# A change to a kernel

A Trainium2 kernel in Tile. Each change is traced through the code before it is run; then its result is given, and at the end why.

## The inputs

From the reference program:

~~~python
D_MODEL = 1024
BATCH = 1
SEQ = 2048
DEPTH = 2
DEC_BATCH = 8
DEC_SEQ = 4
PAST_LEN = 16384
PAGE_SIZE = 128
N_MIXERS = 2
N_CHUNK_LAYERS = (DEPTH + 1) // 2
N_SSM_LAYERS = DEPTH // 2
CHUNK = 128
EXP_A = 2 * D_MODEL
N_GROUPS_A = 8
GROUP_DIM_A = EXP_A // N_GROUPS_A
EXP_B = D_MODEL
SSM_GROUP = 16
N_GROUPS_B = EXP_B // SSM_GROUP
STATE_P = 64
DT_MIN = 1e-3
DT_MAX = 1e-1
EPS = 1e-6
kernel_name = "hybrid_chunk_gmlp_s5_decode_step"
_drawn_inputs = setup_inputs
def setup_inputs(seed: int = 0) -> dict:
    key = jax.random.key(seed)
    ks = jax.random.split(key, 28)
    f32 = jnp.float32
    nrm = lambda k, s, sc: jax.random.normal(k, s, f32) * sc
    na, nb = N_CHUNK_LAYERS, N_SSM_LAYERS
    n_idx = jnp.arange(STATE_P, dtype=f32)
    return {
        "x_prompt": nrm(ks[0], (BATCH, SEQ, D_MODEL), 1.0),
        "x_sample": nrm(ks[1], (DEC_BATCH, DEC_SEQ, D_MODEL), 1.0),
        "state_ssm_re": nrm(ks[2], (nb, DEC_BATCH, N_GROUPS_B, STATE_P), 0.3),
        "state_ssm_im": nrm(ks[3], (nb, DEC_BATCH, N_GROUPS_B, STATE_P), 0.3),
        "norm_pre": 1.0 + nrm(ks[4], (DEPTH, D_MODEL), 0.02),
        "norm_post": 1.0 + nrm(ks[5], (DEPTH, D_MODEL), 0.02),
        "w_in_a": nrm(ks[6], (na, D_MODEL, 3 * EXP_A), D_MODEL ** -0.5),
        "ln_v_g": 1.0 + nrm(ks[7], (na, EXP_A), 0.02),
        "ln_v_b": nrm(ks[8], (na, EXP_A), 0.01),
        "w_s": nrm(ks[9], (na, N_GROUPS_A, CHUNK, CHUNK), CHUNK ** -0.5),
        "b_s": 1.0 + nrm(ks[10], (na, N_GROUPS_A, CHUNK), 0.1),
        "w_out_a": nrm(ks[11], (na, EXP_A, D_MODEL), EXP_A ** -0.5),
        "w_in_b": nrm(ks[12], (nb, D_MODEL, 2 * EXP_B), D_MODEL ** -0.5),
        "a_re": -0.5 + nrm(ks[13], (nb, N_GROUPS_B, STATE_P), 0.01),
        "a_im": jnp.pi * n_idx + nrm(ks[14], (nb, N_GROUPS_B, STATE_P), 0.01),
        "log_dt": jax.random.uniform(ks[15], (nb, N_GROUPS_B), f32, math.log(DT_MIN), math.log(DT_MAX)),
        "b_re": nrm(ks[16], (nb, N_GROUPS_B, STATE_P, SSM_GROUP), (2 * SSM_GROUP) ** -0.5),
        "b_im": nrm(ks[17], (nb, N_GROUPS_B, STATE_P, SSM_GROUP), (2 * SSM_GROUP) ** -0.5),
        "c_re": nrm(ks[18], (nb, N_GROUPS_B, SSM_GROUP, STATE_P), (2 * STATE_P) ** -0.5),
        "c_im": nrm(ks[19], (nb, N_GROUPS_B, SSM_GROUP, STATE_P), (2 * STATE_P) ** -0.5),
        "d_skip": nrm(ks[20], (nb, EXP_B), 1.0),
        "w_glu1": nrm(ks[21], (nb, EXP_B, EXP_B), EXP_B ** -0.5),
        "b_glu1": nrm(ks[22], (nb, EXP_B), 0.01),
        "w_glu2": nrm(ks[23], (nb, EXP_B, EXP_B), EXP_B ** -0.5),
        "b_glu2": nrm(ks[24], (nb, EXP_B), 0.01),
        "w_out_b": nrm(ks[25], (nb, EXP_B, D_MODEL), EXP_B ** -0.5),
    }
def setup_inputs(seed=0):
    import zlib
    import numpy as np
    out = dict(_drawn_inputs(seed))
    spreads = {}
    factors = {'ln_v_g': 8.027, 'ln_v_b': 16.198, 'a_re': 14.847, 'b_glu1': 6.123, 'b_glu2': 21.65}
    for name, (base, spread) in spreads.items():
        noise = np.random.default_rng([zlib.crc32(name.encode()), seed]).standard_normal(out[name].shape)
        drawn = base * np.exp(spread * noise) if base else spread * noise
        out[name] = __import__('jax').numpy.asarray(drawn.astype(out[name].dtype))
    for name, factor in factors.items():
        out[name] = (out[name] * factor).astype(out[name].dtype)
    return out
~~~

## The kernel

This version passes the check below. Parts that the changes do not touch are left out, as marked.

~~~python
from contextlib import ExitStack, contextmanager
import numpy as np
import concourse.bass as bass
import concourse.tile as tile
from concourse import mybir
F32 = mybir.dt.float32
F32R = mybir.dt.float32r
I32 = mybir.dt.int32
AF = mybir.ActivationFunctionType
ALU = mybir.AluOpType
PSUM = bass.MemoryType.PSUM
MUL, ADD, SUB = ALU.mult, ALU.add, ALU.subtract
D = 1024
EXP = 2048
NB = 4
TB = 512
NS = 32
TX = TB + NS
AL = 512
TXP = 640
# ... lines 21 to 25 left out
J = L // 2
KO = (0, 4, 1, 5, 2, 6, 3, 7)
EPS = 1e-6
class Trunk:
    def __init__(self, tc, I, O):
        self.tc, self.nc, self.I, self.O = tc, tc.nc, I, O
        self.ctx = ExitStack()
        self.stk = None
        self.pin = False
        self.prez = []
    def pool(self, name, bufs=1, **kw):
        return self.tc.tile_pool(name=name, bufs=bufs, reuse_waits="tile", **kw)
# ... lines 38 to 42 left out
    def bank(self):
        return self.ps.tile([128, 512], F32, tag="mm", name="mm", bufs=8 - self.na)
    def aux(self):
        return self.ps.tile([128, 512], F32, tag="aux", name="aux", bufs=self.na)
    def mm(self, out, lhsT, rhs, start, stop):
        self.nc.tensor.matmul(out, lhsT, rhs, start=start, stop=stop)
    def mm3(self, out, a, b, first, last):
        self.mm(out, a[0], b[0], first, False)
        self.mm(out, a[0], b[1], False, False)
        self.mm(out, a[1], b[0], False, last)
    def split(self, hi, lo, src, e=None):
        self.nc.scalar.copy(hi, src)
        return (e or self.nc.vector).tensor_tensor(lo, src, hi.bitcast(F32), SUB)
# ... lines 56 to 63 left out
        st = self.wst.tile([128, n], F32, tag="wst", name="wst")
# ... lines 65 to 67 left out
        hi = pool.tile([128, n], F32R, tag="whi", name="whi", align_bytes=AL)
        lo = pool.tile([128, n], F32R, tag="wlo", name="wlo", align_bytes=AL)
        self.lastv = self.split(hi, lo, st)
        return hi.rearrange(pat, **kw), lo.rearrange(pat, **kw)
    def behind(self):
        return self.tc.issue_after(self.lastv.ins)
    def later(self, out, src):
        with self.tc.issue_after(self.last.ins):
            self.nc.sync.dma_start(out, src)
# ... lines 77 to 82 left out
        for _ in range(3):
# ... lines 84 to 93 left out
        for src in srcs:
# ... lines 95 to 98 left out
    def prep(self, xs, P, gbc, hn, col, stk=None):
# ... lines 100 to 102 left out
        ms = self.sm.tile([128, 4], F32, tag="ms", name="ms")[:P, :n]
        for i, x in enumerate(xs):
            for h in range(2):
                j = self.xp.tile([128, 512], mybir.dt.bfloat16, tag="junk", name="junk", bufs=1)[:P]
# ... lines 107 to 127 left out
    def evac(self, o, h, bk, st):
        self.nc.scalar.copy(o[:, h * 512:h * 512 + 512], bk)
        self.nc.vector.bn_stats(st[:, h], bk)
    def post(self, os, sts, P, gbc, res, dst, fast=False, sq=False):
        nc = self.nc
        n = len(os)
        mv = self.sm.tile([128, 4, 2], F32, tag="mv", name="mv")[:P, :n]
        ms = self.sm.tile([128, 4], F32, tag="ms", name="ms")[:P, :n]
        xs = []
        for i in range(n):
            x = self.xp.tile([128, D], F32, tag="x", name="xr")[:P]
            self.later(x, res[i])
            xs.append(x)
            if not sq:
                nc.vector.bn_aggr(mv[:, i], sts[i])
        if sq:
            nc.vector.tensor_tensor(ms, sts[:, 0], sts[:, 1], ADD)
            nc.vector.tensor_scalar(ms, ms, 1.0 / D, None, MUL)
        else:
            nc.vector.tensor_tensor(ms, mv[:, :, 0], mv[:, :, 0], MUL)
            nc.vector.tensor_tensor(ms, ms, mv[:, :, 1], ADD)
        rs = self.rstd(ms, P, n)
        for i, o in enumerate(os):
            nc.vector.scalar_tensor_tensor(o, o, rs[:, i:i + 1], gbc[:P], MUL, MUL)
            (nc.vector if fast else nc.gpsimd).tensor_tensor(xs[i], xs[i], o, ADD)
            (nc.scalar if fast == 1 else nc.gpsimd).dma_start(dst[i], xs[i])
            yield
    def consts(self):
        nc, I = self.nc, self.I
# ... lines 157 to 160 left out
        nc, I = self.nc, self.I
# ... lines 162 to 173 left out
        g = c.tile([128, D], F32, tag="gpost", name="gpost")
        self.later(g, self.I["gpost"][i:i + 1, :].to_broadcast([128, D]))
        return g
    def consts_a2(self, c, tmp):
        nc, I = self.nc, self.I
        self.gpost = self.load_gpost(c, 0)
# ... lines 180 to 184 left out
        for nm, P in (("p", 128), ("s", NS)):
# ... lines 186 to 193 left out
            bs = tmp.tile([128, 8, 128], F32, tag="x", name="bsbc")[:, :, :P]
# ... lines 195 to 197 left out
            for h0 in range(0, 8, hs):
                b = self.aux()
                self.mm(b[:, :hs * P], self.one, ws[:, h0:h0 + hs, :].rearrange("p h t -> p (h t)"), True, True)
                for h in range(h0, h0 + hs):
                    for e in range(2):
                        db = 2 * h + e
# ... lines 204 to 207 left out
    def mm_sample(self, out, st, w, first, last):
        self.mm(out, st, w[0], first, False)
        self.mm(out, st, w[1], False, last)
    def fold_sample(self, dst, b):
        nc = self.nc
        nc.scalar.copy(dst, b[32:64, :])
        nc.vector.tensor_tensor(dst, dst, b[0:32, :], ADD)
    def v_phase(self, b, hn, hook=None, uhook=None):
        nc, I = self.nc, self.I
        smp = b == NB - 1
        self.vq = []
        st = self.sm.tile([128, 4, 4, 6], F32, tag="vst", name="vst")
        if smp:
            self.vs = self.smp.tile([128, EXP], F32, name="vs")
            nc.gpsimd.memset(self.vs, 0.0)
            sts = self.smp.tile([NS, 4, 6], F32, name="vsts")
        for n in range(4):
            bk = [self.bank() for _ in range(4 + smp)]
            for kp in range(4):
# ... lines 227 to 229 left out
                for kk in range(2):
                    k = kp * 2 + kk
                    wk = (w[0][:, kk], w[1][:, kk])
# ... lines 233 to 256 left out
        mv = self.sm.tile([128, 4, 2], F32, tag="vmv", name="vmv")
# ... lines 258 to 263 left out
        self.vst = (mv, rs)
        self.norm_v(0)
    def cv_out(self, h):
        nc, I = self.nc, self.I
        c = slice(h * D, h * D + D)
        cv = self.xp.tile([128, D], F32, tag="x", name="cv")[:NS]
        for op, r in ((MUL, "lngr"), (ADD, "lnbr")):
            gb = self.xp.tile([128, D], F32, tag="x", name="gb")[:NS]
            nc.gpsimd.dma_start(gb, I[r][:, c].to_broadcast([NS, D]))
            nc.vector.tensor_tensor(cv, self.vs[:NS, c] if op == MUL else cv, gb, op)
        nc.gpsimd.dma_start(self.O["cv"][:, c], cv)
    def norm_v(self, n):
        mv, rs = self.vst
        for i in range(4):
            v = self.vq[n][:, i]
            self.nc.vector.tensor_scalar(v, v, mv[:, i, 0:1], rs[:, i:i + 1], SUB, MUL)
    def cols(self, b):
        return [(0, TB)] if b < NB - 1 else [(0, 256), (256, TX - 256)]
    def fmajor(self, w, hn, cols, ks=range(8)):
        bk = [self.bank() for _ in cols]
        for k in ks:
            for (c, n), o in zip(cols, bk):
                self.mm3(o[:, :n], (w[0][:, k], w[1][:, k]),
                         (hn[:, 0, k, c:c + n], hn[:, 1, k, c:c + n]), k == ks[0], k == ks[-1])
        return bk
    def spill(self, b, q):
        with self.tc.issue_after(self.last.ins):
            self.nc.sync.dma_start(self.gat[b // 2][4 * q:4 * q + 4].rearrange("k p x -> p k x"),
                                   self.gq[q][:, :, :TB])
    def spill_sum(self, b, k):
        t = self.gs.tile([128, 512], F32, tag="gs", name="gd", align_bytes=AL)
        g = lambda k: self.gq[k // 4][:, k % 4, :TB]
        with self.behind():
# ... lines 297 to 314 stand in the diff
        hi = pool.tile([128, 1024], F32R, tag="whi", name="whi", align_bytes=AL)
        lo = pool.tile([128, 1024], F32R, tag="wlo", name="wlo", align_bytes=AL)
        self.nc.sync.dma_start(hi.bitcast(F32), src[:, 0])
        self.last = self.nc.sync.dma_start(lo.bitcast(F32), src[:, 1])
        return [x.rearrange("p (a b) -> p a b", a=2) for x in (hi, lo)]
    def uz_phase(self, b, hn, hook=None):
        nc, I = self.nc, self.I
        smp = b == NB - 1
        cols = self.cols(b)
        self.gq = []
        for db in range(16):
            if hook:
                hook(db)
            if b % 2 == 0 and db in (6, 10, 14):
# ... lines 329 to 335 stand in the diff
            gt = self.gq[-1][:, db % 4]
            wu = self.weight(I["wuz"][db, :, 0], (8, 128))
            u = self.fmajor(wu, hn, cols)
            wz = self.weight(I["wuz"][db, :, 1], (8, 128))
            z = self.fmajor(wz, hn, cols)
            a = self.tmp.tile([128, TX], F32, tag="a", name="a")
# ... lines 342 to 344 left out
            vq = self.vq[db // 4]
            if db % 4 == 1 and db < 12:
                self.norm_v(db // 4 + 1)
            if smp and db in (2, 4):
                self.cv_out(db // 2 - 1)
            d0 = (db % 4) * 128
            s = self.bank()
            for i in range(4):
                self.mm(s[:, i * 128:i * 128 + 128], vq[:, i, d0:d0 + 128], self.wsp[:, db // 2], True, True)
            s3 = s.rearrange("p (i t) -> p i t", i=4)
            g3 = gt[:, 0:TB].rearrange("p (i t) -> p i t", i=4)
            R = self.Rp[:, db:db + 1, :].to_broadcast([128, 4, 128])
            nc.vector.scalar_tensor_tensor(g3, s3, self.lng[:, db:db + 1], R, MUL, ADD)
            n = TB
            if smp:
                s2 = self.bank()[:, :NS]
                self.mm(s2, self.vs[:, db * 128:db * 128 + 128], self.wss[:, db // 2], True, True)
                nc.vector.scalar_tensor_tensor(gt[:, TB:TX], s2, self.lng[:, db:db + 1], self.Rs[:, db], MUL, ADD)
                n = TX
            nc.vector.tensor_tensor(gt[:, :n], gt[:, :n], a[:, :n], MUL)
            if b == 0 and db > 3:
                self.cpow(db - 4)
            elif b == 1:
                n = 12 + db + db // 4
# ... lines 369 to 371 left out
            elif b == 2:
                if db == 0:
                    tb2 = self.tc.tile_pool(name="tb2", bufs=2, reuse_waits="tile")
                    p2 = tb2.__enter__()
                if db % 2 == 0:
                    self.bpow(p2, db // 2)
                if db == 15:
                    tb2.__exit__(None, None, None)
    def tmajor(self, nk, src, smp, wsrc, emit, last=False, hook=None):
        for h in range(2):
            bk = [self.bank() for _ in range(4 + smp)]
            inner = last and h == 1
            ws = []
            for kp in range(nk // 2):
                if hook:
                    hook(h * (nk // 2) + kp)
                w = self.weight(wsrc[h, kp], (2, 512))
                ws += [(w[0][:, kk], w[1][:, kk]) for kk in range(2)]
                if not inner:
                    for k in (2 * kp, 2 * kp + 1):
                        s, ss = src(k)
                        f, l = k == 0, k == nk - 1
                        for i in range(4):
                            c = slice(i * 128, i * 128 + 128)
                            self.mm3(bk[i], (s[:, 0, c], s[:, 1, c]), ws[k], f, l)
                        if smp:
                            self.mm_sample(bk[4][:64, :], ss, ws[k], f, l)
            if inner:
                if smp:
                    for k in range(nk):
                        self.mm_sample(bk[4][:64, :], src(k)[1], ws[k], k == 0, k == nk - 1)
                    emit(h, bk[4], 4)
                for i in range(4):
                    c = slice(i * 128, i * 128 + 128)
                    for k in range(nk):
                        s = src(k)[0]
                        self.mm3(bk[i], (s[:, 0, c], s[:, 1, c]), ws[k], k == 0, k == nk - 1)
                    emit(h, bk[i], i)
# ... lines 410 to 424 stand in the diff
                t, kp, c = held
                b11, b12, b22, b21 = (t[:, i] for i in range(4))
                with self.behind():
                    v.tensor_tensor(b11, b12, b11, SUB)
# ... lines 429 to 435 stand in the diff
        nc, I = self.nc, self.I
        v = nc.vector
        smp = s == 1
        oc = self.oc = self.tc.tile_pool(name="oc", bufs=2, reuse_waits="tile")
        p = oc.__enter__()
        top = [self.vg.tile([128, 2, D], F32, tag="vg", name="oq", align_bytes=AL) for _ in range(2)]
        bot = [p.tile([128, 2, D], F32, tag="oq", name="oq") for _ in range(2)]
        T, B = ([o[i // 2][:, i % 2] for i in range(4)] for o in (top, bot))
        if smp:
            os_ = self.xp.tile([128, D], F32, tag="x", name="os")[:NS]
        sts = self.sm.tile([128, 4, 4, 6], F32, tag="vst", name="ost")[:, 0].rearrange("p i x -> p (i x)")
        sts = sts[:, 0:16].rearrange("p (h i) -> p h i", h=2)
        if smp:
            st_s = self.sm.tile([128, 2, 6], F32, tag="ost4", name="ost")
        pend = []
        def squares():
            for r, h, i, x in pend:
                j = self.xp.tile([128, 512], mybir.dt.bfloat16, tag="junk", name="junk", bufs=1)
                nc.scalar.activation(j, x, AF.Square, accum_out=sts[:, h, 4 * r + i:4 * r + i + 1])
            pend.clear()
        c0, c1 = slice(0, 512), slice(512, 1024)
        gq = self.gq
        g = lambda k, c=slice(0, TB): gq[k // 4][:, k % 4, c]
        sc = slice(TB, TX)
        def even(k, src=None):
            t = p.tile([128, 512], F32, tag="ge", name="ge", bufs=4)
            self.later(t, (self.gat if src is None else src)[s][k])
            return t
        def s3(k):
            t = even(k)
            v.tensor_tensor(t, t, g(k), SUB)
            v.tensor_tensor(g(k), g(k), g(k + 8), ADD)
            return t
        def s2(k):
            t = even(k)
            v.tensor_tensor(t, g(k), t, SUB)
            return t
        def s4(k):
            t = even(k, self.gsd)
            v.tensor_tensor(t, t, g(k), SUB)
            return t
        def ssum(k):
            t = self.tmp.tile([128, TX], F32, tag="a", name="a")[:, :NS]
            v.tensor_tensor(t, g(k, sc), g(k + 8, sc), ADD)
            return t
        def fold(b):
            t = self.tmp.tile([128, TX], F32, tag="a", name="a")[:NS, :512]
            self.fold_sample(t, b)
            return t
        def out(i, pr, bk):
            st = lambda r, h, x: pend.append((r, h, i, x))
            t0, t1, b0, b1 = T[i][:, c0], T[i][:, c1], B[i][:, c0], B[i][:, c1]
            if pr == 1:
                nc.scalar.copy(t0, bk)
            elif pr == 6:
                v.tensor_tensor(t1, bk, t0, ADD)
                v.tensor_tensor(b1, bk, b1, ADD)
                v.tensor_tensor(b0, b1, b0, SUB)
                st(1, 0, b0)
            elif pr == 2:
                v.tensor_tensor(t0, bk, t0, ADD)
                st(0, 0, t0)
            elif pr == 7:
                v.tensor_tensor(b1, bk, t0, ADD)
            elif pr == 5:
                v.tensor_tensor(b1, bk, b1, ADD)
                v.tensor_tensor(t1, bk, t1, ADD)
                st(1, 1, b1)
            elif pr == 3:
                v.tensor_tensor(t1, bk, t1, ADD)
                st(0, 1, t1)
            else:
                nc.scalar.copy(b0, bk)
        def out_s(pr, b):
            if pr == 1:
                self.fold_sample(os_[:, c0], b)
            elif pr == 2:
                v.tensor_tensor(os_[:, c0], os_[:, c0], fold(b), ADD)
                v.bn_stats(st_s[:NS, 0], os_[:, c0])
            elif pr == 7:
                self.fold_sample(os_[:, c1], b)
            else:
                v.tensor_tensor(os_[:, c1], fold(b), os_[:, c1], SUB)
                v.bn_stats(st_s[:NS, 1], os_[:, c1])
        low = lambda kp: I["woa"][0, kp]
        wt = lambda i: lambda kp: self.wsd[i, kp]
        plan = ((4, lambda k: g(k + 8), lambda kp: self.wtd[3, kp], None),
# ... lines 523 to 528 left out
        def rows(r, i0, i1, os):
            b = 2 * s + r
            return self.post(os[i0:i1], sts[:, :, 4 * r + i0:4 * r + i1], 128, self.gpost,
                             [I["xp"][b, i] for i in range(i0, i1)],
                             [self.x1c(b)[i] for i in range(i0, i1)], 1 if smp else 2, True)
        def low_rows():
            for i in (0, 2):
                yield from rows(1, i, i + 2, B)
        fl = low_rows()
        for n, (pr, a, wsrc, asmp) in enumerate(plan):
            asmp = asmp if smp else None
            bk = [self.bank() for _ in range(4)]
            bs = self.bank() if asmp else None
            for kp in range(4):
# ... lines 543 to 549 left out
                wk = [(w[0][:, kk], w[1][:, kk]) for kk in range(2)]
                ks = (2 * kp, 2 * kp + 1)
                ts = []
                for k in ks:
                    x = a(k)
                    t = self.gs.tile([128, 2, TB], F32R, tag="gs", name="gs", align_bytes=AL)
# ... lines 556 to 559 left out
                        u = p.tile([128, 2 * NS], F32R, tag="gss", name="gss", align_bytes=256)
# ... lines 561 to 564 left out
                def mm(i, k):
                    c, t = slice(i * 128, i * 128 + 128), ts[k % 2]
                    self.mm3(bk[i], (t[:, 0, c], t[:, 1, c]), wk[k % 2], k == 0, k == 7)
# ... lines 568 to 577 left out
        def fin():
            if smp:
                yield from self.post([os_], [st_s[:NS]], NS, self.gpost, [I["xs"]], [self.x1s])
            if smp:
                yield from fl
            yield from rows(0, 0, 4, T)
            if not smp:
                yield from fl
        return fin()
    def prep_jobs(self, b, src, srcs, gbc, pool, tag, step=2, w=None):
        hn = pool.tile([128, 2, 8, w or (TX if b == NB - 1 else TB)], F32R, tag=tag, name="hn",
                       align_bytes=AL if pool is self.hnp else 256)
# ... lines 590 to 595 left out
        I, held = self.I, []
# ... lines 597 to 614 left out
        for i, (_, f) in enumerate(jobs):
# ... lines 616 to 620 left out
    def layer_a(self):
        I = self.I
        with ExitStack() as s:
            ca = s.enter_context(self.pool("ca"))
            self.vg = s.enter_context(self.pool("vg", 6))
            self.xp = s.enter_context(self.pool("xp", 4))
            self.gs = s.enter_context(self.pool("gs", 3))
            self.tmp = s.enter_context(self.pool("tmp", 2))
            xs0 = self.prep_load([I["xp"][0, 0]], 128)
            self.consts_a(ca, self.xp)
            hn, jobs = self.prep_jobs(0, I["xp"][0], None, self.gpre, self.hnp, "hn", 1)
            self.pre = []
            for i, (load, rest) in enumerate(jobs):
                if i < 2:
                    self.pre.append(self.weight(I["wv"][0, i], (2, 512)))
                rest(load() if i else xs0)
            self.pin = True
            fin = None
            def vhook(n):
                if b == 2:
                    for _ in range((3, 3, 2, 0)[n]):
                        with self.behind():
                            next(fin)
# ... lines 644 to 651 left out
                        self.tables_zoh()
            for b in range(NB):
                if b % 2:
                    self.unhold(hn, held)
                    if b == 3:
                        smp = self.tc.tile_pool(name="smp", bufs=1, reuse_waits="tile")
                        self.smp = smp.__enter__()
# ... lines 659 to 668 stand in the diff
                    self.oc.__exit__(None, None, None)
                if b % 2 == 0:
                    held, jobs = self.prep_held(b + 1, hn)
                    gen = self.steps(jobs)
                    self.uz_phase(b, hn, lambda db: next(gen, None) if db in (8, 10, 12, 13) else None)
                    continue
                self.uz_phase(b, hn)
                if b == 1:
                    self.tb.__exit__(None, None, None)
                    hn, jobs = self.prep_jobs(2, I["xp"][2], None, self.gpre, self.hnp, "hn", 2, TX)
                else:
                    smp.__exit__(None, None, None)
                    g1 = self.load_gpre(ca, 1)
                    hn, jobs = self.prep_jobs(0, self.x1c(0), None, g1, self.hnp, "hn")
                gen = self.steps(jobs)
                fin = self.out_pair(b // 2, lambda i: next(gen, None) if i in (0, 3, 6) else None)
            for u in range(3):
                self.prez.append(self.weight(I["wib"][8 + u], (8, 128)))
                for _ in range((0, 2, 4)[u]):
                    with self.behind():
                        next(fin)
            next(fin, None)
            self.oc.__exit__(None, None, None)
            self.hn1 = [hn]
    def zoh(self, pool, P, lay, nsq):
        nc, I = self.nc, self.I
# ... lines 695 to 697 left out
        T = [ta[:, i] for i in range(16)] + [tb[:, i] for i in range(16)]
        ar, ai, dt, x, k, r, p, e, s, c, z, den, ki, od, sg, t = T[:16]
        ms = T[16]
# ... lines 701 to 764 left out
        sq = [(Ar, Ai)]
# ... lines 766 to 779 left out
    def tables_zoh(self):
        nc, I = self.nc, self.I
        v = nc.vector
        self.tb = self.tc.tile_pool(name="tb", bufs=1, reuse_waits="tile")
# ... lines 784 to 789 left out
        sq, (Fr, Fi), p = self.zoh(self.xp, 128, "s", 7)
        for t, lo in ((U, 1.0), (W, 0.0)):
            v.memset(t[0:64, 0], lo)
            v.memset(t[64:128, 0], 1.0 - lo)
        for n, (ar, ai) in zip((1, 2, 4, 8), sq):
            m = min(n, J + 1 - n)
            sc = self.xp.tile([128, 16, 64], F32, tag="x", name="tsc")[:, :m]
# ... lines 797 to 821 left out
    def tables_e(self):
        nc, v, e = self.nc, self.nc.vector, self.nc.gpsimd
        sq, (Fr, Fi), p = self.zoh(self.xp, 64, "g", 2)
        E = [self.xp.tile([128, 16, 64], F32, tag="x", name="tE")[:64, :J] for _ in range(2)]
# ... lines 826 to 828 left out
        for n, (ar, ai) in zip((1, 2, 4), sq):
            sc = sct[:, :n]
# ... lines 831 to 837 left out
        nc, I = self.nc, self.I
# ... lines 839 to 847 left out
            bs = tp.tile([128, 8, 16], F32, tag="bs", name="bs", bufs=2)
# ... lines 849 to 862 left out
        fb, gl = c // 4, g0 % 8
# ... lines 864 to 888 left out
        nc, I = self.nc, self.I
# ... lines 890 to 901 left out
        t = self.gs.tile([128, 512], F32, tag="gs", name="bt", align_bytes=AL)
# ... lines 903 to 937 left out
                        S = self.hnp.tile([128, 32, 2, CW + 1], F32, tag="hn", name="S",
                                          align_bytes=AL).rearrange("p g r c -> p r g c")
# ... lines 940 to 970 left out
    def relay(self, dst, o, c0, n):
        i0, ni = c0 // 128, n // 128
# ... lines 973 to 975 left out
    def xb_step(self, xf, fb, blocks):
        nc, I = self.nc, self.I
        b0, nb = blocks[0], len(blocks)
# ... lines 979 to 994 left out
        nc, I = self.nc, self.I
        for fb in fbs:
# ... lines 997 to 1012 left out
    def state_in(self, sp, S, u):
# ... lines 1014 to 1016 left out
        for gh in range(2):
# ... lines 1018 to 1020 left out
            B = sp.tile([128, 4, 128], F32, tag="B", name="Bi")
# ... lines 1022 to 1050 left out
    def scan(self, S, t):
        v = self.nc.vector
        t1, t2 = t[:, 0], t[:, 1]
        D = self.dc[3]
# ... lines 1055 to 1059 left out
    def s5_out(self, fp, opa, opb, S):
        nc, I = self.nc, self.I
# ... lines 1062 to 1064 left out
        for u in range(16):
# ... lines 1066 to 1068 left out
            T = opa.tile([128, 4, 128], F32, tag="T", name="T", bufs=3)
# ... lines 1070 to 1103 left out
            yield
    def finals(self, fp, opb, S):
        nc, I = self.nc, self.I
# ... lines 1107 to 1110 left out
        t = opb.tile([128, 2, 2, 4, 64], F32, tag="adv", name="ht", bufs=1)[:, 0, 0].rearrange("p g c -> p (g c)")
# ... lines 1112 to 1124 left out
        nc.gpsimd.dma_start(self.O["sp"], o)
        b = self.aux()
        f = hs.rearrange("p r g b -> p (r g b)")
        for i in range(4):
            nc.tensor.transpose(b[:, i * 128:i * 128 + 128], f[:, i * 128:i * 128 + 128], self.ident)
        o = fp.tile([128, 512], F32, tag="f", name="hso")
        v.tensor_copy(o, b)
        nc.gpsimd.dma_start(self.O["ss"].rearrange("i p n -> p i n"), o.rearrange("p (i n) -> p i n", i=4))
    def layer_c(self):
# ... lines 1134 to 1157 stand in the diff
        t = pool.tile([128, TX if q else TB], F32, tag="y", name="yst", bufs=2 if q else 1)
        nc.sync.dma_start(t[:, :TB].rearrange("p (j c) -> p j c", j=4),
                          self.yd[k].rearrange("j k g c -> (k g) j c")[:, 4 * q:4 * q + 4, :])
        if q == 3:
# ... lines 1162 to 1181 stand in the diff
            w2 = self.weight(I["wg2"][fb], (8, 128))
# ... lines 1183 to 1188 stand in the diff
            if smp:
                nc.sync.dma_start(zt[:, TB:], self.zsd[fb])
            a = self.gt.tile([128, TX], F32, tag="a", name="ga")
            for (c, nn), x1, x2 in zip(cols, p1, p2):
                nc.scalar.activation(a[:, c:c + nn], x2[:, :nn], AF.Sigmoid, bias=self.bg[1][:, fb:fb + 1])
                nc.vector.scalar_tensor_tensor(a[:, c:c + nn], x1[:, :nn], self.bg[0][:, fb:fb + 1], a[:, c:c + nn],
                                               ADD, MUL)
# ... lines 1196 to 1253 stand in the diff
            e.scalar_tensor_tensor(x[:, c], og[:, c], rs, x[:, c], MUL, ADD)
            (nc.scalar, nc.sync)[h].dma_start(dst[:, c], x[:, c])
    def build(self):
        tc = self.tc
        with self.ctx as s:
            dr = s.enter_context(tc.tile_pool(name="dr", bufs=1, space=bass.MemoryType.DRAM))
            self.dr = dr
            self.x1d = dr.tile([16, 128, D], F32, name="x1d")
            self.x1s = dr.tile([NS, D], F32, name="x1s")
            self.cst = s.enter_context(self.pool("cst"))
            self.sm = s.enter_context(self.pool("sm", 2))
            self.wst = s.enter_context(self.pool("wst", 2))
            self.d4, self.d8, *self.dc = (self.cst.tile([128, 2, 2, 32], F32, name=f"d{n}")
                                          for n in (4, 8, 16, 32, 64, 128))
# ... lines 1268 to 1273 stand in the diff
            self.ed = [t(f"ed{i}", [J, 64, 64]) for i in range(2)]
            self.cod = [t(f"cod{i}", [128, 8, J, 16]) for i in range(8)]
            self.td = [t(f"td{i}", [128, 8, 128]) for i in range(8)]
            self.bind = [t(f"bind{i}", [128, 8, 128]) for i in range(8)]
            self.xd = [t(f"xd{i}", [16, 16, 8, CW]) for i in range(8)]
            self.zd = [t(f"zd{i}", [128, NB, 16, 32]) for i in range(8)]
            self.gd = [t(f"gd{i}", [128, 2, 4, NC_]) for i in range(8)]
            self.zsd = [t(f"zsd{i}", [128, NS]) for i in range(8)]
            self.yd = [t(f"yd{i}", [16, 16, 8, NC_]) for i in range(8)]
            self.ysd = [t(f"ysd{i}", [4, 16, 8, 8]) for i in range(8)]
            self.whs, self.wn = [s.enter_context(self.pool("whl", 3))] * 3, 0
# ... lines 1285 to 1292 left out
def _layout(inp):
# ... lines 1294 to 1296 left out
    perm = np.arange(128).reshape(8, 16).T.reshape(-1)
    out["xp"] = c(a["x_prompt"].reshape(16, 128, D)[:, perm]).reshape(4, 4, 128, D)
    out["xs"] = c(a["x_sample"].transpose(1, 0, 2).reshape(NS, D))
    out["gpre"], out["gpost"] = a["norm_pre"], a["norm_post"]
# ... lines 1301 to 1304 left out
    def tm(w, nk):
        return c(w.reshape(nk // 2, 2, 128, 2, 512).transpose(3, 0, 2, 1, 4)).reshape(2, nk // 2, 128, 1024)
# ... lines 1307 to 1321 left out
    ws, bs = a["w_s"][0], a["b_s"][0]
# ... lines 1323 to 1346 left out
def kernel(**inputs):
# ... lines 1348 to 1350 left out
    arrays, I, O = {}, {}, {}
    for n, v in _layout(inputs).items():
        arrays[f"in_{n}_dram"] = v
        I[n] = nc.dram_tensor(f"in_{n}_dram", v.shape, mybir.dt.from_np(v.dtype), kind="ExternalInput").ap()
    for n, shape in _OUTS.items():
        O[n] = nc.dram_tensor(f"out_{n}_dram", shape, F32, kind="ExternalOutput").ap()
    with tile.TileContext(nc, schedule_with_timeline_sim=True) as tc:
        Trunk(tc, I, O).build()
    res = _run(nc, [arrays], core_ids=[0]).results[0]
# ... lines 1360 to 1366 left out
~~~

## The check

Each version is built for the chip and then run in the instruction-level simulator with its race detector on. The run must end, and the outputs must be finite and agree with the reference within bounds. A version can fail by a data race, a semaphore race, a deadlock, NaN or inf, wrong values, a read of memory that it has not written, or a refusal by the build. The simulator fills memory that was never written with NaN and refuses most reads of bytes that still belong to an earlier tile. Tile gives a tile its slot at its first write; tiles of one tag take their slots in the order in which the code first writes them, while other ready work may be reordered; a deadlock over slots is found when the kernel is built. The race detector takes semaphore waits and drains, with what follows from them, as order. Queue order serves between TensorE's matmuls and transposes, except in the row-tile case below; on another engine it does not order a compute instruction's write after an earlier compute instruction's read, whatever the distance. It also counts as data races, when nothing orders them, two engines on one PSUM bank and 32-partition quadrant, reads included; two matmuls from different row tiles of one tiling mode into one bank and quadrant; and two Pool instructions in which different Q7 cores both read or both write the same 16 partitions, the cores being counted from each operand's start partition. A wait on an engine's compute instruction covers its earlier compute instructions. Most reads of SBUF or PSUM bytes last written under another tensor's name are refused, padding included.

## Change 1, to the kernel above

~~~diff
--- before.py
+++ after.py
@@ -297,18 +297,20 @@
             self.nc.vector.tensor_tensor(t, g(k), g(k + 8), ADD)
         self.nc.gpsimd.dma_start(self.gsd[b // 2][k], t)
     def presplit(self, u):
+        if u > len(self.ahead):
+            return
         if u:
-            i, kp, hi, lo = self.held_w
+            out, hi, lo = self.held_w
             with self.tc.issue_after(self.last.ins):
-                self.nc.sync.dma_start(self.wsd[i, kp, :, 0], hi.bitcast(F32))
-                self.nc.sync.dma_start(self.wsd[i, kp, :, 1], lo.bitcast(F32))
+                self.nc.sync.dma_start(out[:, 0], hi.bitcast(F32))
+                self.nc.sync.dma_start(out[:, 1], lo.bitcast(F32))
             self.held_w = hi = lo = None
-        if u < 12:
-            i, kp = (1, 2, 0)[u // 4], u % 4
+        if u < len(self.ahead):
+            src, out = self.ahead[u]
             t, hi, lo = (self.gs.tile([128, 1024], d, tag="gs", name="ws", align_bytes=AL) for d in (F32, F32R, F32R))
-            self.later(t, self.wtd[i, kp])
+            self.later(t, src)
             self.split(hi, lo, t)
-            self.held_w = i, kp, hi, lo
+            self.held_w = out, hi, lo
     def weight_ready(self, src):
         pool = self.whs[self.wn % len(self.whs)]
         self.wn += 1
@@ -329,7 +331,7 @@
                 self.spill(b, (db - 6) // 4)
             if b % 2 == 0 and db > 8:
                 self.spill_sum(b, db - 9)
-            if b == 1 and db < 13:
+            if b % 2:
                 self.presplit(db)
             if db % 4 == 0:
                 self.gq.append(self.vg.tile([128, 4, TX], F32, tag="vg", name="gq", align_bytes=AL))
@@ -410,15 +412,15 @@
             else:
                 for i in range(4 + smp):
                     emit(h, bk[i], i)
-    def combine_w(self):
-        v, w = self.nc.vector, self.I["woa"]
+    def combine_w(self, w, nk, dst):
+        v = self.nc.vector
         held = None
-        for s in range(9):
+        for s in range(2 * nk + 1):
             nxt = None
-            if s < 8:
+            if s < 2 * nk:
                 kp, c = s // 2, slice((s % 2) * 512, (s % 2) * 512 + 512)
                 t = self.vg.tile([128, 4, 512], F32, tag="vg", name="tw", align_bytes=AL)
-                for i, (h, k) in enumerate(((0, kp), (1, kp), (1, kp + 4), (0, kp + 4))):
+                for i, (h, k) in enumerate(((0, kp), (1, kp), (1, kp + nk), (0, kp + nk))):
                     self.later(t[:, i], w[h, k][:, c])
                 nxt = t, kp, c
             if held:
@@ -429,7 +431,7 @@
                     v.tensor_tensor(b12, b22, b12, SUB)
                     v.tensor_tensor(b22, b22, b11, SUB)
                     v.tensor_tensor(b21, b22, b21, SUB)
-                self.nc.gpsimd.dma_start(self.wtd[:, kp].rearrange("i p x -> p i x")[:, :, c], t)
+                self.nc.gpsimd.dma_start(dst[:, kp].rearrange("i p x -> p i x")[:, :, c], t)
             held = nxt
             yield
     def out_pair(self, s, hook):
@@ -659,10 +661,17 @@
                         self.stk = self.smp.tile([128, 8, 2 * NS], F32R, name="stk", align_bytes=AL)
                         for e in range(2):
                             self.nc.gpsimd.tensor_copy(self.stk[:, :, e * NS:e * NS + NS], hn[:, e, :, TB:TX])
-                cw = self.combine_w() if b == 1 else None
-                self.v_phase(b, hn, vhook, (lambda i: i % 2 == 0 and next(cw)) if cw else None)
-                if cw:
+                if b % 2:
+                    nk, iv = (4, 2) if b == 1 else (2, 4)
+                    cw = self.combine_w(I["woa" if b == 1 else "wob"], nk, self.wtd if b == 1 else self.wtb)
+                    if b == 1:
+                        self.ahead = [(self.wtd[i, kp], self.wsd[i, kp]) for i in (1, 2, 0) for kp in range(4)]
+                    else:
+                        self.ahead = [(self.plan_b(i, kp), self.wsb[i, kp]) for i in range(7) for kp in range(2)]
+                    self.v_phase(b, hn, vhook, lambda i: i % iv == 0 and next(cw))
                     next(cw)
+                else:
+                    self.v_phase(b, hn, vhook)
                 if b == 1:
                     self.tables_e()
                 if b == 2:
@@ -1134,24 +1143,40 @@
         nc, I = self.nc, self.I
         with ExitStack() as s:
             cc = self.cc = s.enter_context(self.pool("cc"))
+            self.yb = s.enter_context(self.pool("yb"))
             self.mp = s.enter_context(self.pool("mp"))
             self.gt = s.enter_context(self.pool("gt", 2))
             self.xp = s.enter_context(self.pool("xp3", 4))
-            self.op2 = s.enter_context(self.pool("op2", 6))
-            self.whs = self.whs + [s.enter_context(self.pool("whl2", 1))] * 1
+            self.gs = s.enter_context(self.pool("gs2", 4))
             self.bg = []
             for nm in ("bg1", "bg2"):
                 t = cc.tile([128, 8], F32, name=nm)
                 nc.sync.dma_start(t, I[nm])
                 self.bg.append(t)
-            y = self.y0
-            for q in range(4):
-                m, stk = self.glu(q, y)
-                if q < 3:
-                    y = self.load_y(q + 1)
-                self.out_b(q, m, stk)
+            y1 = self.y_tile(1)
+            m0 = self.glu(0, self.y0, lambda fb: self.y_part(self.yp, y1, 1, KO[fb]))
+            y2 = self.y_tile(2)
+            m1 = self.glu(1, y1, lambda fb: self.y_part(self.yp, y2, 2, KO[fb]))
+            fin = self.out_b(0, m0, m1)
+            y3 = []
+            def hook(fb):
+                if fb < 4:
+                    for _ in range(2):
+                        with self.behind():
+                            next(fin)
+                    return
+                if fb == 4:
+                    next(fin, None)
+                    y3.append(self.y_tile(3))
+                for k in KO[2 * fb - 8:2 * fb - 6]:
+                    self.y_part(self.yp, y3[0], 3, k)
+            m2 = self.glu(2, y2, hook)
+            m3 = self.glu(3, y3[0], lambda fb: None)
+            for _ in self.out_b(1, m2, m3):
+                pass
     def y_tile(self, q):
-        return self.yq.tile([128, 2, 8, TX if q == 3 else TB], F32R, tag="hb3", name="y", align_bytes=256)
+        pool, tag = (self.yb, "yb") if q % 2 else (self.yq, "hb3")
+        return pool.tile([128, 2, 8, TX if q == 3 else TB], F32R, tag=tag, name="y", align_bytes=256)
     def y_part(self, pool, y, q, k):
         nc = self.nc
         n = TX if q == 3 else TB
@@ -1162,20 +1187,14 @@
             nc.sync.dma_start(t[:, TB:].rearrange("p (j c) -> p j c", j=4),
                               self.ysd[k].rearrange("j k g c -> (k g) j c"))
         self.split(y[:, 0, k, :n], y[:, 1, k, :n], t[:, :n])
-    def load_y(self, q):
-        y = self.y_tile(q)
-        for k in KO:
-            self.y_part(self.yp, y, q, k)
-        return y
-    def glu(self, q, y):
+    def glu(self, q, y, hook):
         nc, I = self.nc, self.I
         smp = q == 3
         cols = [(0, TB)] if q < 3 else [(0, 256), (256, TX - 256)]
         n = TX if smp else TB
-        m = self.mp.tile([128, 2, 8, TXP], F32R, tag="m", name="m", align_bytes=AL)
+        m = self.mp.tile([128, 8, TX], F32, tag="m", name="m", bufs=2)
         if q == 0:
             self.gpost = None
-        stk = self.mp.tile([128, 8, 2 * NS], F32R, name="stk2", align_bytes=AL) if smp else None
         for fb in range(8):
             w1 = self.weight(I["wg1"][fb], (8, 128))
             p1 = self.fmajor(w1, y, cols, KO)
@@ -1183,6 +1202,7 @@
             if self.gpost is None:
                 self.gpost = self.load_gpost(self.cc, 1)
             p2 = self.fmajor(w2, y, cols, KO)
+            hook(fb)
             zt = self.gt.tile([128, TX], F32, tag="z", name="zt")
             nc.sync.dma_start(zt[:, :TB].rearrange("p (b x) -> p b x", b=NB),
                               self.zd[fb][:, :, 4 * q:4 * q + 4, :].rearrange("p b j c -> p b (j c)"))
@@ -1196,58 +1216,175 @@
             sz = self.gt.tile([128, TX], F32, tag="s", name="gs")
             nc.scalar.activation(sz[:, :n], zt[:, :n], AF.Sigmoid)
             nc.gpsimd.tensor_tensor(sz[:, :n], zt[:, :n], sz[:, :n], MUL)
-            nc.vector.tensor_tensor(a[:, :TB].rearrange("p (j b c) -> p j b c", j=4, b=4),
+            nc.vector.tensor_tensor(m[:, fb, :TB].rearrange("p (j b c) -> p j b c", j=4, b=4),
                                     a[:, :TB].rearrange("p (j b c) -> p j b c", j=4, b=4),
                                     sz[:, :TB].rearrange("p (b j c) -> p j b c", j=4, b=4), MUL)
             if smp:
-                nc.vector.tensor_tensor(a[:, TB:], a[:, TB:], sz[:, TB:], MUL)
-            self.split(m[:, 0, fb, :n], m[:, 1, fb, :n], a[:, :n])
-            if smp:
-                for e in range(2):
-                    nc.gpsimd.tensor_copy(stk[:, fb, e * NS:(e + 1) * NS], m[:, e, fb, TB:TX])
-        return m, stk
-    def out_b(self, q, m, stk):
-        nc, I = self.nc, self.I
-        smp = q == 3
-        o = [self.op2.tile([128, D], F32, tag="o", name="o") for _ in range(4)]
+                nc.vector.tensor_tensor(m[:, fb, TB:], a[:, TB:], sz[:, TB:], MUL)
+        return m
+    def plan_b(self, i, kp):
+        w, t = self.I["wob"], self.wtb
+        return (t[3, kp], w[0, kp], t[1, kp], t[2, kp], t[0, kp], w[1, kp + 2], w[0, kp + 2])[i]
+    def out_b(self, s, me, mo):
+        nc = self.nc
+        v = nc.vector
+        smp = s == 1
+        o = self.yb.tile([128, 8, D], F32, tag="yb", name="o", align_bytes=256)
+        T, B = ([o[:, 4 * r + i] for i in range(4)] for r in range(2))
+        c0, c1, sc = slice(0, 512), slice(512, 1024), slice(TB, TX)
+        yo = self.O["yp"].rearrange("(c j) d -> j c d", j=16)
+        sts = self.sm.tile([128, 4, 4, 6], F32, tag="vst", name="ost")[:, 0].rearrange("p i x -> p (i x)")
+        sts = sts[:, 0:16].rearrange("p (h i) -> p h i", h=2)
         if smp:
-            os_ = self.op2.tile([128, D], F32, tag="o", name="os")[:NS]
-        sts = [self.sm.tile([128, 2, 6], F32, tag=f"ost{i}", name="ost") for i in range(4 + smp)]
-        yo = self.O["yp"].rearrange("(c j) d -> j c d", j=16)
-        def src(k):
-            return m[:, :, k], (stk[:, k] if smp else None)
-        def emit(h, bk, i):
-            c = slice(h * 512, h * 512 + 512)
-            if i == 4:
-                self.fold_sample(os_[:, c], bk)
-                nc.vector.bn_stats(sts[4][:NS, h], os_[:, c])
-                nc.gpsimd.tensor_tensor(os_[:, c], os_[:, c], self.gpost[:NS, c], MUL)
-            elif smp:
-                nc.vector.bn_stats(sts[i][:, h], bk)
-                nc.vector.tensor_tensor(o[i][:, c], bk, self.gpost[:, c], MUL)
+            os_ = self.yq.tile([128, D], F32, tag="hb3", name="os", align_bytes=256)[:NS]
+            st_s = self.sm.tile([128, 2, 6], F32, tag="ost4", name="ost")
+        pend = []
+        def squares():
+            for r, h, i, x in pend:
+                j = self.mp.tile([128, 512], mybir.dt.bfloat16, tag="junk", name="junk", bufs=1)
+                nc.scalar.activation(j, x, AF.Square, accum_out=sts[:, h, 4 * r + i:4 * r + i + 1])
+                if smp and r == 0:
+                    v.tensor_tensor(x, x, self.gpost[:, h * 512:h * 512 + 512], MUL)
+            pend.clear()
+        E, O = (lambda k, c=slice(0, TB), m=m: m[:, k, c] for m in (me, mo))
+        def tmp():
+            return self.mp.tile([128, 512], F32, tag="ge", name="ge", bufs=2)
+        def s3(k):
+            t = tmp()
+            v.tensor_tensor(t, E(k), O(k), SUB)
+            v.tensor_tensor(O(k), O(k), O(k + 4), ADD)
+            return t
+        def s2(k):
+            v.tensor_tensor(E(k), O(k), E(k), SUB)
+            return E(k)
+        def s4(k):
+            t = tmp()
+            v.tensor_tensor(t, E(k + 4), E(k), SUB)
+            return t
+        def ssum(k):
+            t = self.gt.tile([128, TX], F32, tag="s", name="ssum")[:, :NS]
+            v.tensor_tensor(t, O(k, sc), O(k + 4, sc), ADD)
+            return t
+        def fold(b):
+            t = self.gt.tile([128, TX], F32, tag="s", name="fold")[:NS, :512]
+            self.fold_sample(t, b)
+            return t
+        def out(i, pr, bk):
+            st = lambda r, h, x: pend.append((r, h, i, x))
+            t0, t1, b0, b1 = T[i][:, c0], T[i][:, c1], B[i][:, c0], B[i][:, c1]
+            if pr == 1:
+                nc.scalar.copy(t0, bk)
+            elif pr == 6:
+                v.tensor_tensor(t1, bk, t0, ADD)
+                v.tensor_tensor(b1, bk, b1, ADD)
+                v.tensor_tensor(b0, b1, b0, SUB)
+                st(1, 0, b0)
+            elif pr == 2:
+                v.tensor_tensor(t0, bk, t0, ADD)
+                st(0, 0, t0)
+                if smp:
+                    squares()
+                    self.post1(T[i], sts[:, :, i], 128, self.x1d[8 * s + i], yo[8 * s + i], v, True)
+            elif pr == 7:
+                v.tensor_tensor(b1, bk, t0, ADD)
+            elif pr == 5:
+                v.tensor_tensor(b1, bk, b1, ADD)
+                v.tensor_tensor(t1, bk, t1, ADD)
+                st(1, 1, b1)
+            elif pr == 3:
+                v.tensor_tensor(t1, bk, t1, ADD)
+                st(0, 1, t1)
             else:
-                self.evac(o[i], h, bk, sts[i])
-            if smp and h:
-                if i == 4:
-                    self.post1(os_, sts[4][:NS], NS, self.x1s, self.O["ys"], nc.vector)
-                else:
-                    self.post1(o[i], sts[i], 128, self.x1d[4 * q + i], yo[4 * q + i],
-                               nc.vector)
-        self.tmajor(8, src, smp, I["wob"], emit, smp)
-        if not smp:
-            j = 4 * q
-            for _ in self.post(o, sts, 128, self.gpost, [self.x1d[j + i] for i in range(4)],
-                               [yo[j + i] for i in range(4)]):
-                pass
-    def post1(self, og, st, P, res, dst, e):
+                nc.scalar.copy(b0, bk)
+        def out_s(pr, b):
+            if pr == 1:
+                self.fold_sample(os_[:, c0], b)
+            elif pr == 2:
+                v.tensor_tensor(os_[:, c0], os_[:, c0], fold(b), ADD)
+                v.bn_stats(st_s[:NS, 0], os_[:, c0])
+                v.tensor_tensor(os_, os_, self.gpost[:NS], MUL)
+                self.post1(os_, st_s[:NS], NS, self.x1s, self.O["ys"], v)
+            elif pr == 7:
+                self.fold_sample(os_[:, c1], b)
+            else:
+                v.tensor_tensor(os_[:, c1], fold(b), os_[:, c1], SUB)
+                v.bn_stats(st_s[:NS, 1], os_[:, c1])
+        def rows(r, i0, i1):
+            j = 8 * s + 4 * r
+            return self.post((T, B)[r][i0:i1], sts[:, :, 4 * r + i0:4 * r + i1], 128, self.gpost,
+                             [self.x1d[j + i] for i in range(i0, i1)], [yo[j + i] for i in range(i0, i1)],
+                             False if smp else 2, True)
+        def low_rows():
+            for i in (0, 2):
+                yield from rows(1, i, i + 2)
+        fl = low_rows()
+        plan = ((4, lambda k: O(k + 4), None),
+                (1, E, lambda k: O(k, sc)),
+                (7, s3, lambda k: O(k, sc)),
+                (6, s2, None),
+                (5, O, None),
+                (3, s4, ssum),
+                (2, lambda k: E(k + 4), lambda k: O(k + 4, sc)))
+        for n, (pr, a, asmp) in enumerate(plan):
+            asmp = asmp if smp else None
+            bk = [self.bank() for _ in range(4)]
+            bs = self.bank() if asmp else None
+            inner = smp and pr == 2
+            ts, wk = [], []
+            for kp in range(2):
+                if kp == 1:
+                    squares()
+                if smp and n > 4:
+                    with self.behind():
+                        next(fl)
+                w = self.weight_ready(self.wsb[n, kp])
+                for kk in range(2):
+                    k = 2 * kp + kk
+                    wk.append((w[0][:, kk], w[1][:, kk]))
+                    t = self.gs.tile([128, 2, TB], F32R, tag="gs", name="gs", align_bytes=AL)
+                    self.lastv = self.split(t[:, 0], t[:, 1], a(k))
+                    ts.append(t)
+                    if asmp:
+                        y = asmp(k)
+                        u = self.mp.tile([128, 2 * NS], F32R, tag="gss", name="gss", bufs=2, align_bytes=256)
+                        self.split(u[:, :NS], u[:, NS:], y)
+                        self.mm_sample(bs[:64, :], u, wk[k], k == 0, k == 3)
+                if asmp and kp:
+                    out_s(pr, bs)
+                def mm(i, k):
+                    c, t = slice(i * 128, i * 128 + 128), ts[k]
+                    self.mm3(bk[i], (t[:, 0, c], t[:, 1, c]), wk[k], k == 0, k == 3)
+                ks = (2 * kp, 2 * kp + 1)
+                if kp == 0 and not inner:
+                    for k in ks:
+                        for i in range(4):
+                            mm(i, k)
+                elif kp:
+                    for i in range(4):
+                        for k in (range(4) if inner else ks):
+                            mm(i, k)
+                        out(i, pr, bk[i])
+        squares()
+        def fin():
+            if not smp:
+                yield from rows(0, 0, 4)
+                yield from fl
+            else:
+                yield from fl
+        return fin()
+    def post1(self, og, st, P, res, dst, e, sq=False):
         nc = self.nc
         v = nc.vector
         mv = self.sm.tile([128, 4, 2], F32, tag="mv", name="mv")[:P, 0]
         ms = self.sm.tile([128, 4], F32, tag="ms", name="ms")[:P, :1]
         x = self.xp.tile([128, D], F32, tag="x", name="xr")[:P]
         self.later(x, res)
-        v.bn_aggr(mv, st)
-        v.scalar_tensor_tensor(ms, mv[:, 0:1], mv[:, 0:1], mv[:, 1:2], MUL, ADD)
+        if sq:
+            v.tensor_tensor(ms, st[:, 0:1], st[:, 1:2], ADD)
+            v.tensor_scalar(ms, ms, 1.0 / D, None, MUL)
+        else:
+            v.bn_aggr(mv, st)
+            v.scalar_tensor_tensor(ms, mv[:, 0:1], mv[:, 0:1], mv[:, 1:2], MUL, ADD)
         rs = self.rstd(ms, P, 1)
         for h in range(2):
             c = slice(h * 512, h * 512 + 512)
@@ -1268,6 +1405,8 @@
             t = lambda n, shape: dr.tile(shape, F32, name=n)
             self.gat = [t(f"gat{i}", [16, 128, TB]) for i in range(2)]
             self.wtd = t("wtd", [4, 4, 128, 1024])
+            self.wtb = t("wtb", [4, 2, 128, 1024])
+            self.wsb = t("wsb", [7, 2, 128, 2, 1024])
             self.wsd = t("wsd", [3, 4, 128, 2, 1024])
             self.gsd = [t(f"gsd{i}", [8, 128, TB]) for i in range(2)]
             self.bsd = t("bsd", [128, 64, 16])
~~~

### Trace

1. The diff, in order.
   - `presplit`: the list `self.ahead` replaces fixed counts (tag `gs`, `wsd`/`wsb`).
   - `uz_phase`: `presplit(db)` now also runs for b == 3.
   - `combine_w`: parameters `w, nk, dst`; tag `vg`.
   - `layer_a`: `combine_w` also runs at b == 3 on `wob` into `wtb`.
   - `layer_c`: pools `yb` and `gs2` come in, `op2` and `whl2` go. `glu` takes hooks, and `out_b` works on pairs.
   - `y_tile`: odd q uses `yb`. `load_y` goes.
   - `glu`: `m` is plain F32, `[128, 8, TX]`, two buffers.
   - `out_b`: seven-product scheme with `pend`, `squares`, `fl`, `sts`. `post1` gains `sq`.
   - `build`: DRAM tiles `wtb` and `wsb`.

2. `presplit` trips. At b == 1 `ahead` has 12 entries: db 0 loads entry 0, db 6 stores entry 5 and loads entry 6, db 12 only stores entry 11, and db 13 to 15 return at `if u > len(self.ahead)`. At b == 3 there are 14 entries: db 14 stores entry 13 and db 15 returns. Every `wsb[n, kp]`, n 0..6 and kp 0..1, is written under that name before `weight_ready(self.wsb[n, kp])`. This closes.

3. `combine_w` at nk = 2. s runs 0..4, so there are five yields. With iv = 4, if the hook's index runs 0..15 as it must for b == 1 (eight nexts there plus one is nine, which is 2·4+1), there are four nexts, and the trailing `next(cw)` makes five. The last trip stores s = 3. Indices `kp + nk` reach 3, and `tm` with nk 8 gives four kp. `wtb` is complete when `uz_phase` for b == 3 begins, in program order, and Tile tracks the DRAM tile. This closes.

4. Is the algebra right? `combine_w` leaves t[0] = B12−B11, t[1] = B22−B12, t[2] = B22−t[0], t[3] = t[2]−B21. `plan_b` gives 4→t[3], 1→B11, 7→t[1], 6→t[2], 5→t[0], 3→B22, 2→B21. On the left: `s3` forms E−O and turns O(k) into O(k)+O(k+4), `s2` turns E(k) into O−E, and `s4` forms E(k+4)−E(k). `out` then gives t0 = P1+P2, t1 = P1+P6+P5+P3, b0 = P1+P7+P6−P4, b1 = P1+P7+P6+P5. These are the four Winograd blocks. The sample columns (TB onward) are untouched by `s3`, and (x1+x2)B22 − x1(B22−B12) is x1B12+x2B22. The values agree.

5. Slots in layer C. `yb` (presumably one buffer) takes y1, o of s = 0, y3, o of s = 1. y3 is created at fb == 4 after `next(fin, None)`. At s = 0 `fin` yields 4 + 4 = 8 times, fb 0..3 take two each, and the ninth ends it, so o's readers precede y3's first write. `m` has two buffers: m2 is first written after `out_b(0, m0, m1)` has issued every read of m0. `gs` has four buffers, and the `inner` product holds exactly four. No cycle appears. Bytes: `mp` falls from 43,008 to 34,816 + 4,096 + 1,024 + 512 = 40,448, `op2` (24,576) and `whl2` (8,192) go, and `yb` (34,816) and `gs2` (16,384) come, a net growth of 15,872 bytes per partition. The total cannot be formed, because pools such as `whl` and `hb3` are opened with unprinted neighbours.

6. PSUM and engine legality. `bank()` gives four banks plus `bs`. Vector ops read one PSUM operand each (`v.tensor_tensor(t1, bk, t0, ADD)`). Tile orders engine accesses per bank. `squares` is a ScalarE activation from SBUF with an accumulator output, the form `out_pair` already uses. No new Pool instruction touches PSUM. This closes.

7. Are the sums of squares there when the rows are finished? The accumulators are `sts[:, h, 4*r+i]`, a fresh `vst` tile in every `out_b`, written only by `squares()`. `st` merely appends to `pend`. First s = 0: `smp` is False, so nothing calls `fl` in the loop, the final `squares()` flushes, and `fin` comes afterwards. All sixteen entries are written. This half closes.

8. Now s = 1, by trips.
   - n = 3 (pr 6), kp 1: `out` appends (1, 0, i, b0).
   - n = 4 (pr 5), kp 0: nothing is flushed. kp 1: `squares()` at the top writes `sts[:, 0, 4..7]`. Then `out` appends (1, 1, i, b1) for i 0..3. These are pending when the trip ends.
   - n = 5 (pr 3), kp 0: `if kp == 1: squares()` is false. `if smp and n > 4:` is true, so `next(fl)` runs.

9. Could the generator defer its reading? `low_rows` enters `rows(1, 0, 2)`, and `post` runs from its top to its first `yield`. With `sq` True it issues `nc.vector.tensor_tensor(ms, sts[:, 0], sts[:, 1], ADD)` with `sts` sliced to columns 4:6. So `sts[:, 1, 4]` and `sts[:, 1, 5]` are read here. Their only writer is the `squares()` at n = 5, kp 1, later in program order. Tile derives dependencies from the traced order, so the later activation becomes a write after this read, never its producer.

10. Does an earlier write under this tile's name cover those bytes? The flush at n = 4 wrote h = 0 only. Columns with r = 0 come at n = 6. There is no memset of `sts`. The slot comes from tag `vst` in `sm` with two buffers, used earlier by `v_phase` and by other `ost` tiles, so the eight bytes hold another tile's data. The same call also scales b1 of rows 0 and 1 in place (`scalar_tensor_tensor(o, o, ...)` in `post`), before it is squared at kp 1.

11. Remaining places. For row 0, `out` at n = 6 calls `squares()` and then `post1(..., sts[:, :, i], ...)`. t1 was flushed at n = 6, kp 1, and t0 just before, so that path is ordered. `fl` is advanced four times in the loop, and the last `fin` only ends it. `os_` gets c0 and c1 before `post1`.

12. Weighing. Slot order, algebra and presplit counts hold. The one fault found is certain on every schedule, since program order itself puts the read of `sts[:, 1, 4:6]` before its writer. The expected first symptom is a refused read of bytes that this tile has not written and that belong to an earlier `vst` tile. Wrong values would follow only if that were let through. A build refusal for space remains a smaller possibility.

Verdict before the run: it reads memory that it has not written, or goes out of bounds (chance of passing: 4 in 100).

### Result

The version read memory that it had not written, or went out of bounds.

~~~text
RuntimeError: Attempt to read data for sbuf tensor ost_21521 (id: 2514) accessed memory that's potentially conflicting with
  - ost_11794 (line 448, 
~~~

## Trying a fix

Steps 8 and 9 found it: `ost_21521` is likely the `sts` of the second `out_b`, and `ost_11794` from line 448 the `ost` of `out_pair`, same tag `vst`. A repair must flush `pend` before the first `next(fl)`, at n = 5, kp 0; postponing `fl` would change its four steps.

~~~diff
--- before.py
+++ after.py
@@ -1333,5 +1333,5 @@
             ts, wk = [], []
             for kp in range(2):
-                if kp == 1:
+                if kp == 1 or smp and n == 5:
                     squares()
                 if smp and n > 4:
~~~

At n = 5, kp 0 `pend` holds the four (1, 1, i, b1) entries, so the flush writes `sts[:, 1, 4:8]` before `fl` reads 4:6 and, at n = 6, 6:8. It also squares b1 before `post` scales it. No tile or slot is added. `squares()` at kp 1 then finds an empty list. What remains is a second fault hidden behind the first, such as a wrong value or a race in the last product; that seems less likely than a pass. Chance of passing: 85 in 100.

The patched version passed the check.

The run confirms that the earlier flush removes the refused read and that no second fault shows under the check; the patched version was not run on a chip. The patch cures the fault and gives up no part of the change. "postponing `fl` would change its four steps" is too strong: a first call at n = 5, kp 1, behind `squares()`, with one trip calling twice, also makes four and is another place to mend.

## Why change 1 failed

The deciding rule comes from the code, with Tile's tracing of dependencies in program order: a later write cannot feed an earlier read, so a deferred accumulator write must be issued before its reader. Before the change `emit` wrote the statistics with `bn_stats` at once, in `evac` or directly, and `post` or `post1` came afterwards.

The fault would show on a chip too: at s = 1 the code reads stale sums into `rstd` for rows 0 and 1 of `B` and gives wrong outputs (not run).

The trace in hindsight. Steps 8 and 9 decided it. Step 10 is false in part: it says that the call "scales b1 of rows 0 and 1 in place" before b1 is squared at kp 1. `post` yields after each row, so in the failing version the first `next(fl)` scales only row 0. Row 1 is scaled by the second call, at n = 5, kp = 1, after the `squares()` that opens that trip.

The bytes in step 5 recount correctly: 43,008 to 40,448 in `mp`, and 15,872 net over the pools that it names. The step leaves out the small tags `ost0` to `ost3`, which `out_b` no longer uses in `sm`. The first result settles its open space doubt, since the build got through to the simulator. Step 3 rests on the left-out lines that call the hook. Step 6 rests on the left-out start value of `na`. The patched version shares the rest of the change, and its pass bears out the conclusions of steps 2 to 5 under the check.

To carry over. When accumulator writes are deferred into a pending list and a generator later reads them, walk the flush points and the `next` calls trip by trip and confirm that every entry is flushed before the call that reads it.
